# A change to a kernel

A Trainium2 kernel in Tile for eight cores. Each change is traced through the code before it is run; then its result is given, and at the end why.

## The inputs

From the reference program:

~~~python
D_MODEL = 1024
BATCH = 1
SEQ = 1024
DEPTH = 2
CTX_LEN = 256
GRID_W = 64
HGRN_HEADS = 8
HGRN_HEAD_DIM = D_MODEL // HGRN_HEADS
CHUNK = 64
CONV_WIDTH = 3
FFN_HIDDEN = ((8 * D_MODEL + 3 * 256 - 1) // (3 * 256)) * 256
N_HGRN_LAYERS = (DEPTH + 1) // 2
N_CONV_LAYERS = DEPTH // 2
N_MOD = 6
EPS = 1e-6
F_FLOOR = 1e-6
kernel_name = "hybrid_hgrn2_shortconv_dit_trunk"
_drawn_inputs = setup_float32
def setup_float32(seed: int = 0) -> dict:
    key = jax.random.key(0)
    ks = jax.random.split(key, 16)
    d = D_MODEL
    def nrm(k, shape, scale):
        return scale * jax.random.normal(k, shape, jnp.float32)
    return {
        "x": nrm(ks[0], (BATCH, SEQ, d), 1.0),
        "c": nrm(ks[1], (BATCH, d), 1.0),
        "ctx": nrm(ks[2], (BATCH, CTX_LEN, d), 1.0),
        "c_ctx": nrm(ks[3], (d,), 1.0),
        "ada_w": nrm(ks[4], (DEPTH, d, N_MOD * d), 0.5 * d ** -0.5),
        "ada_b": nrm(ks[5], (DEPTH, N_MOD * d), 0.01),
        "norm_w": 1.0 + nrm(ks[6], (DEPTH, 4, d), 0.05),
        "hgrn_w_in": nrm(ks[7], (N_HGRN_LAYERS, d, 5 * d), d ** -0.5),
        "hgrn_w_out": nrm(ks[8], (N_HGRN_LAYERS, d, d), d ** -0.5),
        "hgrn_gnorm": 1.0 + nrm(ks[9], (N_HGRN_LAYERS, HGRN_HEAD_DIM), 0.05),
        "hgrn_lb": 1.0 + nrm(ks[10], (N_HGRN_LAYERS, HGRN_HEADS * HGRN_HEAD_DIM), 0.5),
        "conv_w_in": nrm(ks[11], (N_CONV_LAYERS, d, 3 * d), d ** -0.5),
        "conv_w": nrm(ks[12], (N_CONV_LAYERS, CONV_WIDTH, d), CONV_WIDTH ** -0.5),
        "conv_w_out": nrm(ks[13], (N_CONV_LAYERS, d, d), d ** -0.5),
        "ffn_w_in": nrm(ks[14], (DEPTH, d, 2 * FFN_HIDDEN), d ** -0.5),
        "ffn_w_out": nrm(ks[15], (DEPTH, FFN_HIDDEN, d), FFN_HIDDEN ** -0.5),
    }
def setup_float32(seed=0):
    import zlib
    import numpy as np
    out = dict(_drawn_inputs(seed))
    spreads = {}
    factors = {'ctx': 37.297, 'c_ctx': 26.881, 'hgrn_gnorm': 8.731}
    for name, (base, spread) in spreads.items():
        noise = np.random.default_rng([zlib.crc32(name.encode()), seed]).standard_normal(out[name].shape)
        drawn = base * np.exp(spread * noise) if base else spread * noise
        out[name] = __import__('jax').numpy.asarray(drawn.astype(out[name].dtype))
    for name, factor in factors.items():
        out[name] = (out[name] * factor).astype(out[name].dtype)
    return out
def setup_inputs():
    return {k: jnp.asarray(v).astype(jnp.bfloat16) for k, v in setup_float32(0).items()}
~~~

## The kernel

This version passes the check below. Parts that the changes do not touch are left out, as marked.

~~~python
import numpy as np
import ml_dtypes
import concourse.bass as bass
import concourse.tile as tile
from concourse import mybir
from concourse.libnrt import PhysicalAddress, get_dma_mask_from_physical
A = mybir.AluOpType
AF = mybir.ActivationFunctionType
F32 = mybir.dt.float32
BF = mybir.dt.bfloat16
I32 = mybir.dt.int32
U8 = mybir.dt.uint8
ALL = [list(range(8))]
PSUM = bass.MemoryType.PSUM
EPS = 1e-6
def input_shard_spec():
    return {
        "ffn_w_out": (None, "hbm", None),
        "conv_w_out": (None, "hbm", None),
        "conv_w": (None, None, "hbm"),
    }
# ... lines 22 to 35 stand in the diff
    pc = tc.alloc_tile_pool(name="pc", bufs=1)
    pH = tc.alloc_tile_pool(name="pH", bufs=1, side="right")
    pA = tc.alloc_tile_pool(name="pA", bufs=1, side="right")
    a2a = pc.tile([128, 8, 128], BF, name="a2a")
# ... lines 40 to 55 stand in the diff
                me = arm.pa
                peer = PhysicalAddress(me.node_id, me.rid, me.pnc ^ 1)
                m = get_dma_mask_from_physical(me.phys, peer.phys)
                cc.remote_dma(dst, src, remote_sem=s, pid=peer.pnc, routing_id=peer.rid, dma_engine_mask=m)
            cc.wait_inc(s, 16, acquire=[acq])
        def newton(pool, ss, shape, n, tag):
            m = pool.tile(shape, F32, name=tag + "m", tag=tag + "m")
# ... lines 63 to 70 stand in the diff
                V.scalar_tensor_tensor(y[:], t[:], 1.5, y[:], A.add, A.mult)
# ... lines 72 to 113 stand in the diff
            if q < 2:
                dma(t[:], adaw[0][:, :, bass.ds(pid * 512 + 2048 + 256 * q, 256)])
# ... lines 116 to 121 stand in the diff
        ACT.activation(csig[:], tp[:, 0:16], AF.Sigmoid)
        scT = pA.tile([128, 2, 8], BF, name="scT")
        V.tensor_tensor(scT[:].rearrange("p a b -> p (a b)"), tp[:, 0:16], csig[:], A.mult)
        mp = mmt()
        for blk in range(2):
            for j in range(8):
                PE.matmul(mp[:, blk * 2:blk * 2 + 2], ada0[:, j, blk * 128:(blk + 1) * 128], scT[:, :, j],
                          start=(j == 0), stop=(j == 7))
        m1 = pA.tile([128, 2, 2], F32, name="m1")
        V.tensor_copy(m1[:].rearrange("p a b -> p (a b)"), mp[:, 0:4])
# ... lines 132 to 224 stand in the diff
                w = adc[blk // 2][:, j, (blk % 2) * 128:(blk % 2) * 128 + 128]
                PE.matmul(mp[:, blk:blk + 1], w, scT[:, 0, j:j + 1], start=(j == 0), stop=(j == 7))
        m2 = pH.tile([128, 10], F32, name="m2")
        V.tensor_copy(m2[:], mp[:, 0:10])
        s = cc.sems[next(semi)]
        inc = cc.remote_dma_broadcast_einops(G2[:], m2[:], remote_sem=s, repeat="R p a -> S p R a")
        cc.wait_inc(s, inc, acquire=[G2[:]])
        mL0 = pc.tile([128, 4, 8], F32, name="mL0")
        mL1 = pc.tile([128, 6, 8], F32, name="mL1")
        V.tensor_tensor(mL0[:].rearrange("p a b -> p (a b)").rearrange("p (r k) -> p r k", r=8), G2[:, :, 0:4],
                        ab[:, 16:48].rearrange("p (r k) -> p r k", r=8), A.add)
        V.tensor_tensor(mL1[:].rearrange("p a b -> p (a b)").rearrange("p (r k) -> p r k", r=8), G2[:, :, 4:10],
                        ab[:, 48:96].rearrange("p (r k) -> p r k", r=8), A.add)
# ... lines 238 to 242 left out
        for k, (g, n1, n2, sc, sh) in enumerate(spec):
            gw = pc.tile([128, 8], F32, name=f"gw{k}")
            V.tensor_tensor(gw[:], g, n1, A.mult)
            av = None
            if n2 is not None:
                av = pc.tile([128, 8], F32, name=f"av{k}")
                V.scalar_tensor_tensor(av[:], sc, 1.0, n2, A.add, A.mult)
            seq.append((gw, av, sh))
        xres = pc.tile([128, 8, 128], F32, name="xres")
        tp = tpt()
        for j in range(8):
            PE.transpose(tp[:, j * 128:(j + 1) * 128], xown[:, j * 128:(j + 1) * 128], ident[:])
# ... lines 255 to 358 stand in the diff
        ps.release()
        pH.release()
        pD = tc.alloc_tile_pool(name="pD", bufs=1, side="right", reuse_waits="tile")
        ps = tc.alloc_tile_pool(name="ps2", bufs=1, space=PSUM)
# ... lines 363 to 391 stand in the diff
                V.tensor_tensor(xo[:], xr, yg[:], A.add)
                tp = ps.tile([64, 1024], BF, name="tpf", tag="st", bufs=2)
                for j in range(8):
                    PE.transpose(tp[:, j * 128:(j + 1) * 128], xo[:, j, :], ident[:])
                xf = pD.tile([64, 1024], BF, name=f"xf{h}")
                ACT.activation(xf[:], tp[:], AF.Copy)
                s = cc.sems[next(semi)]
                inc = cc.remote_dma_broadcast_einops(fin[h][:], xf[:], remote_sem=s, repeat="R p f -> S p R f")
                cc.wait_inc(s, inc, acquire=[fin[h][:]])
                dma(outs[0][0].rearrange("(r h p) f -> h p r f", h=2, p=64)[h], fin[h][:])
# ... lines 402 to 420 stand in the diff
            for i in range(11):
                p = ps.tile([128, 2, 128], F32, name="f1", tag="f1", bufs=2)
                for g in range(2):
                    for j in range(8):
                        PE.matmul(p[:, g, :].rearrange("p (a b) -> p a b", a=2), win_t[j // 4][:, j % 4, g, i * 128:(i + 1) * 128],
                                  hc[:, :, j, :], start=(j == 0), stop=(j == 7))
# ... lines 427 to 438 stand in the diff
            V.memset(u[:], 0.0)
            us.append(u)
        def conv(h, stage):
            hc = hcs[stage][h]
            at = pD.tile([128, 4, 128], BF, name="ac", tag="ac", bufs=2)
            for i in range(4):
                p = ps.tile([128, 3, 2, 64], F32, name="f1", tag="f1", bufs=2)
                for g in range(3):
                    for j in range(8):
                        PE.matmul(p[:, g], cwin[:, j, g, i * 128:(i + 1) * 128],
                                  hc[:, :, j, :], start=(j == 0), stop=(j == 7))
                cs = pD.tile([128, 2, 64], F32, name="cs", tag="cs", bufs=2)
                ACT.activation(cs[:], p[:, 1], AF.Copy)
                u = us[i % 2]
                V.tensor_tensor(u[:, :, 1:65], cs[:], p[:, 2], A.mult)
                t = pD.tile([128, 2, 64], F32, name="ctmp", tag="ctmp", bufs=2)
                ACT.activation(t[:], u[:, :, 0:64], AF.Copy, scale=cvw[:, 0, i:i + 1])
# ... lines 456 to 489 stand in the diff
    pdr.release()
    pc.release()
~~~

## The check

Each version is built for the chip and then run in the instruction-level simulator with its race detector on. The run must end, and the outputs must be finite and agree with the reference within bounds. A version can fail by a data race, a semaphore race, a deadlock, NaN or inf, wrong values, a read of memory that it has not written, or a refusal by the build. The simulator fills memory that was never written with NaN and refuses most reads of bytes that still belong to an earlier tile. Tile gives a tile its slot at its first write; tiles of one tag take their slots in the order in which the code first writes them, while other ready work may be reordered; a deadlock over slots is found when the kernel is built. The race detector takes semaphore waits and drains, with what follows from them, as order. Queue order serves between TensorE's matmuls and transposes, except in the row-tile case below; on another engine it does not order a compute instruction's write after an earlier compute instruction's read, whatever the distance. It also counts as data races, when nothing orders them, two engines on one PSUM bank and 32-partition quadrant, reads included; two matmuls from different row tiles of one tiling mode into one bank and quadrant; and two Pool instructions in which different Q7 cores both read or both write the same 16 partitions, the cores being counted from each operand's start partition. A wait on an engine's compute instruction covers its earlier compute instructions. Most reads of SBUF or PSUM bytes last written under another tensor's name are refused, padding included.

## Change 1, to the kernel above

~~~diff
--- before.py
+++ after.py
@@ -22,14 +22,15 @@
 def kernel(tc, ins, outs):
     nc = tc.nc
     ident_np = np.eye(128, dtype=ml_dtypes.bfloat16)
-    mask_np = np.zeros((128, 7, 128), np.uint8)
-    ii = np.arange(128)
-    for l in range(7):
+    ii, tt = np.arange(128)[:, None] % 32, np.arange(256)[None, :] % 32
+    mask_np = np.zeros((128, 5, 256), np.uint8)
+    for l in range(5):
         b = 1 << l
-        mask_np[:, l, :] = ((ii[:, None] // (2 * b) == ii[None, :] // (2 * b))
-                            & (ii[:, None] // b != ii[None, :] // b))
+        mask_np[:, l, :] = (ii // (2 * b) == tt // (2 * b)) & (ii // b != tt // b)
+    dmask_np = (ii == tt).astype(ml_dtypes.bfloat16)
     ident_d = nc.inline_tensor(ident_np, "ident_c")
     mask_d = nc.inline_tensor(mask_np, "mask_c")
+    dmask_d = nc.inline_tensor(dmask_np, "dmask_c")
     pid = nc.sync.partition_id()
     par = pid % 2
     V, ACT, PE, PL = nc.vector, nc.scalar, nc.tensor, nc.gpsimd
@@ -40,16 +41,18 @@
     G1 = pc.tile([128, 8, 2, 2], F32, name="G1")
     G2 = pc.tile([128, 8, 10], F32, name="G2")
     hcs = [[pc.tile([128, 2, 8, 64], BF, name=f"hc{s}{h}") for h in range(2)] for s in range(3)]
-    yrs = [[pc.tile([128, 8, 64], BF, name=f"yr{s}{h}") for h in range(2)] for s in range(3)]
+    yrs = [[[pc.tile([128, 4, 64], BF, name=f"yr{s}{h}{k}") for k in range(2)] for h in range(2)] for s in range(3)]
+    hx = [pA.tile([128, 8, 4, 160], BF, name=f"hx{k}") for k in range(2)]
     pdr = tc.alloc_tile_pool(name="pdr", bufs=1, space=bass.MemoryType.DRAM)
     fin = [pdr.tile([64, 8, 1024], BF, name=f"fin{h}") for h in range(2)]
-    shared = [a2a[:], G1[:], G2[:]] + [t[:, 1] for p in hcs for t in p] + [t[:] for p in yrs for t in p] + [t[:] for t in fin]
+    shared = [a2a[:], G1[:], G2[:], hx[0][:], hx[1][:]] + [t[:, 1] for p in hcs for t in p] + [t[:] for p in yrs for q in p for t in q] + [t[:] for t in fin]
     ident = pc.tile([128, 128], BF, name="ident")
-    mask = pH.tile([128, 7, 128], U8, name="mask")
+    mask = pH.tile([128, 5, 256], U8, name="mask")
+    dmask = pH.tile([128, 256], BF, name="dmask")
     ones = pc.tile([128, 128], BF, name="ones")
     V.memset(ones[:], 1.0)
-    with tc.collective(replica_groups=ALL, shared_outs=shared, sems=20) as cc:
-        semi = iter(range(20))
+    with tc.collective(replica_groups=ALL, shared_outs=shared, sems=30) as cc:
+        semi = iter(range(30))
         def p2p(dst, src, acq):
             s = cc.sems[next(semi)]
             for arm in tc.SwitchCoreId([mybir.EngineType.Pool], n=128):
@@ -63,8 +66,7 @@
             V.tensor_scalar(m[:], ss, 1.0 / n, EPS, A.mult, A.add)
             t = pool.tile(shape, F32, name=tag + "t", tag=tag + "t")
             y = pool.tile(shape, F32, name=tag + "y", tag=tag + "y")
-            V.tensor_scalar(t[:].bitcast(I32), m[:].bitcast(I32), 1, None, A.logical_shift_right)
-            V.tensor_scalar(y[:].bitcast(I32), t[:].bitcast(I32), -1, 0x5f3759df, A.mult, A.add)
+            V.tensor_scalar(y[:].bitcast(I32), m[:].bitcast(I32), -0.5, 0x5f3759df, A.mult, A.add)
             for _ in range(2):
                 V.scalar_tensor_tensor(t[:], y[:], -0.5, y[:], A.mult, A.mult)
                 V.tensor_tensor(t[:], t[:], m[:], A.mult)
@@ -72,42 +74,48 @@
             return y
         ps = tc.alloc_tile_pool(name="ps1", bufs=1, space=PSUM)
         def mmt():
-            return ps.tile([128, 512], F32, name="mm", tag="mm", bufs=4)
+            return ps.tile([128, 512], F32, name="mm", tag="mm", bufs=3)
+        def sct(n=64):
+            return ps.tile([128, 8, n], F32, name="sc", tag="sc", bufs=2)
         def tpt():
-            return ps.tile([128, 1024], BF, name="tp", tag="tp", bufs=2)
-        dma = nc.sync.dma_start
+            return ps.tile([128, 1024], BF, name="tp", tag="tp", bufs=3)
+        DEPTH = 3
+        issued = []
+        def dma(out, in_):
+            i = nc.sync.dma_start(out, in_)
+            i = getattr(i, "ins", i)
+            if len(issued) >= DEPTH:
+                tc.add_manual_dep(i, issued[-DEPTH].name, mybir.DependencyInfo(
+                    mybir.DependencyClass.Sync, mybir.DependencyReason.DATA), reason="pace")
+            issued.append(i)
+        pdma = nc.gpsimd.dma_start
+        sdma = nc.sync.dma_start
         cr = pA.tile([16, 128], BF, name="cr")
-        dma(cr[0:8, :], ins["c"][0].rearrange("(j p) -> j p", p=128))
-        dma(cr[8:16, :], ins["c_ctx"][:].rearrange("(j p) -> j p", p=128))
-        dma(ident[:], ident_d[:, :])
+        sdma(cr[0:8, :], ins["c"][0].rearrange("(j p) -> j p", p=128))
+        sdma(cr[8:16, :], ins["c_ctx"][:].rearrange("(j p) -> j p", p=128))
+        xown = pH.tile([128, 1024], BF, name="xown")
+        sdma(xown[:], ins["x"][0, bass.ds(pid * 128, 128), :])
         ada0 = pA.tile([128, 8, 256], BF, name="ada0")
         adaw = [ins["ada_w"][l].rearrange("(j p) f -> p j f", p=128) for l in range(2)]
-        dma(ada0[:], adaw[0][:, :, bass.ds(pid * 256, 256)])
-        xts = []
-        for i in range(2):
-            t = pA.tile([128, 1024], BF, name=f"ct{i}")
-            dma(t[:], ins["ctx"][0, i * 128:(i + 1) * 128, :])
-            xts.append(t)
-        for i in range(8):
-            t = pA.tile([128, 1024], BF, name=f"xt{i}")
-            dma(t[:], ins["x"][0, i * 128:(i + 1) * 128, :])
-            xts.append(t)
+        sdma(ada0[:], adaw[0][:, :, bass.ds(pid * 256, 256)])
+        cown = pA.tile([32, 1024], BF, name="cown")
+        sdma(cown[:], ins["ctx"][0, bass.ds(pid * 32, 32), :])
+        pdma(ident[:], ident_d[:, :])
         nwr = pA.tile([64, 128], BF, name="nwr")
-        dma(nwr[:], ins["norm_w"].rearrange("l n (j p) -> (l n j) p", p=128))
+        pdma(nwr[:], ins["norm_w"].rearrange("l n (j p) -> (l n j) p", p=128))
         abr = pA.tile([96, 128], BF, name="abr")
-        dma(abr[:], ins["ada_b"].rearrange("l (j p) -> (l j) p", p=128))
+        pdma(abr[:], ins["ada_b"].rearrange("l (j p) -> (l j) p", p=128))
+        W = [pA.tile([128, 8, 128], BF, name=f"W{t}") for t in range(5)]
+        win = ins["hgrn_w_in"][0].rearrange("(j p) f -> p j f", p=128)
+        for t in (2, 0, 3):
+            dma(W[t][:], win[:, :, bass.ds(t * 1024 + pid * 128, 128)])
         cvr = pA.tile([13, 128], BF, name="cvr")
-        dma(cvr[0:12, :], ins["conv_w"][0].rearrange("w (j p) -> (w j) p", p=128))
-        dma(cvr[12:13, :], ins["hgrn_gnorm"][:, :])
-        W = pA.tile([128, 8, 5, 128], BF, name="W")
-        win = ins["hgrn_w_in"][0].rearrange("(j p) f -> p j f", p=128)
-        for t in (2, 3, 0, 1, 4):
-            dma(W[:, :, t, :], win[:, :, bass.ds(t * 1024 + pid * 128, 128)])
-        dma(mask[:], mask_d[:, :, :])
-        xown = pH.tile([128, 1024], BF, name="xown")
-        dma(xown[:], ins["x"][0, bass.ds(pid * 128, 128), :])
-        wout = pc.tile([128, 8, 1024], BF, name="wout", tag="wout")
-        dma(wout[:], ins["hgrn_w_out"][0].rearrange("(j p) f -> p j f", p=128))
+        pdma(cvr[0:12, :], ins["conv_w"][0].rearrange("w (j p) -> (w j) p", p=128))
+        pdma(cvr[12:13, :], ins["hgrn_gnorm"][:, :])
+        pdma(mask[:], mask_d[:, :, :])
+        pdma(dmask[:], dmask_d[:, :])
+        for t in (1, 4):
+            dma(W[t][:], win[:, :, bass.ds(t * 1024 + pid * 128, 128)])
         adc = []
         for q in range(5):
             t = pA.tile([128, 8, 256], BF, name=f"adc{q}", tag="adc", bufs=2)
@@ -116,6 +124,24 @@
             else:
                 dma(t[:], adaw[1][:, :, bass.ds(pid * 768 + 256 * (q - 2), 256)])
             adc.append(t)
+        wout = pc.tile([128, 8, 1024], BF, name="wout", tag="wout")
+        wo_d = ins["hgrn_w_out"][0].rearrange("(j p) f -> p j f", p=128)
+        for q in range(4):
+            dma(wout[:, 2 * q:2 * q + 2, :], wo_d[:, 2 * q:2 * q + 2, :])
+        def fin_load(l, q, pool, tag):
+            t = pool.tile([128, 4, 2, 1408], BF, name=f"fi{l}{q}", tag=tag)
+            w = ins["ffn_w_in"][l].rearrange("(j p) f -> p j f", p=128)
+            for j in range(4):
+                for g in range(2):
+                    dma(t[:, j, g, :], w[:, 4 * q + j, bass.ds(par * 1408 + g * 2816, 1408)])
+            return t
+        def ffn_out_load(l, pool, tag):
+            t = pool.tile([128, 11, 1024], BF, name=f"fo{l}", tag=tag)
+            w = ins["ffn_w_out"][l].rearrange("(j p) f -> p j f", p=128)
+            for k in range(0, 11, 2):
+                dma(t[:, k:min(11, k + 2), :], w[:, k:min(11, k + 2), :])
+            return t
+        f0in = [fin_load(0, q, pc, f"fA{q}") for q in range(2)]
         tp = tpt()
         PE.transpose(tp[:, 0:16], cr[:, :], ident[0:16, 0:16])
         csig = pA.tile([128, 16], F32, name="csig")
@@ -132,93 +158,200 @@
         s = cc.sems[next(semi)]
         inc = cc.remote_dma_broadcast_einops(G1[:], m1[:], remote_sem=s, repeat="R p a b -> S p R a b")
         cc.wait_inc(s, inc, acquire=[G1[:]])
+        ssx = pA.tile([128, 2], F32, name="ssx")
+        V.memset(ssx[:], 1.0)
+        junk = pA.tile([128, 1024], BF, name="junk")
+        junk2 = pA.tile([32, 1024], BF, name="junk2")
+        ACT.activation(junk[:], xown[:], AF.Square, accum_out=ssx[:, 0:1])
+        V.scalar_tensor_tensor(junk2[:], cown[:], 1.0, cown[:], A.mult, A.mult, accum_out=ssx[0:32, 1:2])
+        r = newton(pA, ssx[:], [128, 2], 1024.0, "nx")
+        xn = pA.tile([128, 1024], BF, name="xn")
+        V.tensor_scalar(xn[:], xown[:], r[:, 0:1], None, A.mult)
+        cn = pA.tile([32, 1024], BF, name="cn")
+        V.tensor_scalar(cn[:], cown[:], r[0:32, 1:2], None, A.mult)
         tp = tpt()
         PE.transpose(tp[:, 0:64], nwr[:, :], ident[0:64, 0:64])
         PE.transpose(tp[:, 64:160], abr[:, :], ident[0:96, 0:96])
-        PE.transpose(tp[:, 160:173], cvr[:, :], ident[0:13, 0:13])
-        cst = pc.tile([128, 173], F32, name="cst")
-        V.tensor_copy(cst[:], tp[:, 0:173])
+        cst = pc.tile([128, 160], F32, name="cst")
+        V.tensor_copy(cst[:], tp[:, 0:160])
         nw = cst[:, 0:64].rearrange("p (l n j) -> p l n j", l=2, n=4)
         ab = cst[:, 64:160]
-        cvw = cst[:, 160:172].rearrange("p (w j) -> p w j", w=3)
-        gn = cst[:, 172:173]
         mod1 = pH.tile([128, 2, 16], F32, name="mod1")
         aS = pH.tile([128, 2, 8], F32, name="aS")
         for c in range(2):
             V.tensor_tensor(mod1[:, c, :], G1[:].rearrange("p r a b -> p (r a) b")[:, :, c], ab[:, 0:16], A.add)
             V.scalar_tensor_tensor(aS[:, c, :], mod1[:, c, 8:16], 1.0, nw[:, 0, 0, :], A.add, A.mult)
-        ssx = pA.tile([128, 10], F32, name="ssx")
-        junk = pA.tile([128, 1024], BF, name="junk")
-        junk2 = pA.tile([128, 1024], BF, name="junk2")
-        rsx = []
-        for g0, g1 in ((0, 2), (2, 6), (6, 10)):
-            for i in range(g0, g1):
-                if i % 2 == 0:
-                    ACT.activation(junk[:], xts[i][:], AF.Square, accum_out=ssx[:, i:i + 1])
-                else:
-                    V.scalar_tensor_tensor(junk2[:], xts[i][:], 1.0, xts[i][:], A.mult, A.mult,
-                                           accum_out=ssx[:, i:i + 1])
-            r = newton(pA, ssx[:, g0:g1], [128, g1 - g0], 1024.0, f"nx{g0}")
-            for i in range(g0, g1):
-                V.tensor_scalar(xts[i][:], xts[i][:], r[:, i - g0:i - g0 + 1], None, A.mult)
-        hT = pA.tile([128, 8, 1280], BF, name="hT")
-        def evac(k, dst, src, a, sh):
-            if k % 2 == 0:
-                ACT.activation(dst, src, AF.Identity, bias=sh, scale=a)
-            else:
-                V.tensor_scalar(dst, src, a, sh, A.mult, A.add)
-        for jg in range(2):
-            tp = tpt()
+        ho = [pA.tile([128, 4, 160], BF, name=f"ho{k}") for k in range(2)]
+        tx = tpt()
+        tcx = tpt()
+        for j in range(8):
+            PE.transpose(tx[:, j * 128:(j + 1) * 128], xn[:, j * 128:(j + 1) * 128], ident[:])
+            PE.transpose(tcx[:, j * 32:(j + 1) * 32], cn[:, j * 128:(j + 1) * 128], ident[0:32, 0:32])
+        for k in range(2):
             for j4 in range(4):
-                j = jg * 4 + j4
-                for i in range(2):
-                    PE.transpose(tp[:, j4 * 256 + i * 128:j4 * 256 + i * 128 + 128], xts[i][:, j * 128:(j + 1) * 128], ident[:])
-            for j4 in range(4):
-                j = jg * 4 + j4
-                evac(j, hT[:, j, 0:256], tp[:, j4 * 256:(j4 + 1) * 256], aS[:, 1, j:j + 1], mod1[:, 1, j:j + 1])
-        for j in range(8):
-            tp = tpt()
-            for i in range(8):
-                PE.transpose(tp[:, i * 128:(i + 1) * 128], xts[2 + i][:, j * 128:(j + 1) * 128], ident[:])
-            evac(j, hT[:, j, 256:1280], tp[:], aS[:, 0, j:j + 1], mod1[:, 0, j:j + 1])
+                j = 4 * k + j4
+                V.tensor_scalar(ho[k][:, j4, 32:160], tx[:, j * 128:(j + 1) * 128], aS[:, 0, j:j + 1], mod1[:, 0, j:j + 1],
+                                A.mult, A.add)
+                ACT.activation(ho[k][:, j4, 0:32], tcx[:, j * 32:(j + 1) * 32], AF.Identity, bias=mod1[:, 1, j:j + 1],
+                               scale=aS[:, 1, j:j + 1])
+            s = cc.sems[next(semi)]
+            inc = cc.remote_dma_broadcast_einops(hx[k][:], ho[k][:], remote_sem=s, repeat="R p a b -> S p R a b")
+            cc.wait_inc(s, inc, acquire=[hx[k][:]])
         F = [pH.tile([128, 1280], F32, name=f"F{d}") for d in range(2)]
         K = [pH.tile([128, 1280], BF, name=f"K{d}") for d in range(2)]
         Q = [pH.tile([128, 1024], BF, name=f"Q{d}") for d in range(2)]
         q0 = pH.tile([128, 1024], BF, name="q0")
         vt = pH.tile([128, 10, 128], BF, name="vt")
         gs = pH.tile([128, 8, 128], BF, name="gs")
-        def proj(t, lo, hi):
+        def tok(j, n):
+            h = hx[j // 4]
+            return h[:, :, j % 4, 0:32] if n == 0 else h[:, 4 * n - 4:4 * n, j % 4, 32:160]
+        def tchunk(j, i):
+            h = hx[j // 4]
+            return h[:, 4 * i:4 * i + 4, j % 4, 0:32] if i < 2 else h[:, i - 2, j % 4, 32:160]
+        def proj_mm(p, t, n, j0, j1):
+            for j in range(j0, j1):
+                PE.matmul(p[:, 0:256] if n == 0 else p[:], W[t][:, j, :], tok(j, n), start=(j == 0), stop=(j == 7))
+        cols = [(0, 256), (256, 768), (768, 1280)]
+        def gate_evac(p, d, n):
+            lo, hi = cols[n]
+            ACT.activation(F[d][:, lo:hi], p[:, 0:hi - lo], AF.Sigmoid)
+            ACT.activation(K[d][:, lo:hi], p[:, 0:hi - lo], AF.Sigmoid, scale=-1.0)
+            V.tensor_scalar(F[d][:, lo:hi], F[d][:, lo:hi], 1e-6, None, A.max)
+        pz = [mmt() for _ in range(3)]
+        pq = [sct()[:].rearrange("p a b -> p (a b)") for _ in range(2)]
+        zo = (1, 2, 0)
+        for j0 in (0, 4):
+            for n in zo[:2]:
+                proj_mm(pz[n], 2, n, j0, j0 + 4)
+            for n in range(2):
+                proj_mm(pq[n], 0, n + 1, j0, j0 + 4)
+            proj_mm(pz[0], 2, 0, j0, j0 + 4)
+        for n in zo[:2]:
+            gate_evac(pz[n], 0, n)
+        for n in range(2):
+            ACT.activation(q0[:, 512 * n:512 * n + 512], pq[n], AF.Copy, scale=128.0 ** -0.5)
+        gate_evac(pz[0], 0, 0)
+        for n in zo:
             p = mmt()
-            for j in range(8):
-                PE.matmul(p[:, 0:hi - lo], W[:, j, t, :], hT[:, j, lo:hi], start=(j == 0), stop=(j == 7))
-            return p
+            proj_mm(p, 3, n, 0, 8)
+            gate_evac(p, 1, n)
+        def filler_v():
+            for i0 in (0, 4, 8):
+                n = min(4, 10 - i0)
+                p = mmt()
+                for i in range(n):
+                    for j in range(8):
+                        PE.matmul(p[:, i * 128:(i + 1) * 128], tchunk(j, i0 + i), W[1][:, j, :],
+                                  start=(j == 0), stop=(j == 7))
+                ACT.activation(vt[:, i0:i0 + n, :].rearrange("p a b -> p (a b)"), p[:, 0:n * 128], AF.Copy)
+                yield
+        def filler_g():
+            for i0 in (0, 4):
+                p = mmt()
+                for i in range(4):
+                    for j in range(8):
+                        PE.matmul(p[:, i * 128:(i + 1) * 128], tchunk(j, 2 + i0 + i), W[4][:, j, :],
+                                  start=(j == 0), stop=(j == 7))
+                sg = pA.tile([128, 512], BF, name="sgq", tag="sgq", bufs=2)
+                ACT.activation(sg[:], p[:], AF.Sigmoid)
+                V.tensor_tensor(gs[:, i0:i0 + 4, :].rearrange("p a b -> p (a b)"), p[:], sg[:], A.mult)
+                yield
+        def fillers():
+            yield from filler_v()
+            yield from filler_g()
+        fill = fillers()
+        P = pH.tile([128, 8, 128], BF, name="P")
+        Pc = pH.tile([128, 256], BF, name="Pc")
+        Pd = pH.tile([128, 256], BF, name="Pd")
+        def blocks(lhs, rhs, view=None):
+            t = sct(32)
+            for c in range(8):
+                for q in range(4):
+                    o = c * 128 + q * 32
+                    ov, rv = t[q * 32:(q + 1) * 32, c, :], rhs[:, o:o + 32]
+                    if view is not None:
+                        ov, rv = view(ov), view(rv)
+                    PE.matmul(ov, lhs[:, 256 + o:256 + o + 32], rv, start=True, stop=True)
+            return t[:].rearrange("p a b -> p (a b)")
         for d in range(2):
-            for lo, hi in ((0, 256), (256, 768), (768, 1280)):
-                p = proj(2 + d, lo, hi)
-                ACT.activation(F[d][:, lo:hi], p[:, 0:hi - lo], AF.Sigmoid)
-                ACT.activation(K[d][:, lo:hi], p[:, 0:hi - lo], AF.Sigmoid, scale=-1.0)
-                V.tensor_scalar(F[d][:, lo:hi], F[d][:, lo:hi], 1e-6, None, A.max)
+            V.tensor_tensor(Q[d][:], q0[:], F[d][:, 256:], A.mult)
+            t = blocks(K[d], q0)
             if d == 0:
-                for n in range(2):
-                    p = proj(0, 256 + 512 * n, 768 + 512 * n)
-                    ACT.activation(q0[:, 512 * n:512 * n + 512], p[:], AF.Copy, scale=128.0 ** -0.5)
-        for i0 in (0, 4, 8):
-            n = min(4, 10 - i0)
+                ACT.activation(Pc[:], t, AF.Copy)
+            else:
+                V.tensor_tensor(Pd[:], t, dmask[:], A.mult)
+        T = [F[d][:, 256:] for d in range(2)]
+        RC = [pH.tile([128, 256], F32, name=f"RC{d}") for d in range(2)]
+        one1 = pH.tile([128, 1], F32, name="one1")
+        V.memset(one1[:], 1.0)
+        KT = [pH.tile([128, 10, 128], BF, name=f"KT{d}") for d in range(2)]
+        S0 = [None, None]
+        for l in range(7):
+            b = 1 << l
+            Tn = []
+            for d in range(2):
+                def vw(a, k=1 - d, b=b):
+                    return a.rearrange("p (n two b) -> p n two b", two=2, b=b)[:, :, k, :]
+                if l < 5:
+                    t = blocks(K[d], Q[d], vw)
+                    V.copy_predicated(vw(Pc[:]), vw(mask[:, l, :]), vw(t))
+                elif l == 5:
+                    t = sct(32)
+                    for c in range(8):
+                        for q in (d, d + 2):
+                            o = c * 128 + q * 32
+                            o2 = c * 128 + (q ^ 1) * 32
+                            PE.matmul(t[q * 32:(q + 1) * 32, c, :], K[d][:, 256 + o:256 + o + 32], Q[d][:, o2:o2 + 32],
+                                      start=True, stop=True)
+                    for q in (d, d + 2):
+                        ACT.activation(P[q * 32:(q + 1) * 32, :, (q ^ 1) * 32:(q ^ 1) * 32 + 32],
+                                       t[q * 32:(q + 1) * 32, :, :], AF.Copy)
+                else:
+                    t = sct(64)
+                    for c in range(8):
+                        o, o2 = c * 128 + d * 64, c * 128 + (1 - d) * 64
+                        PE.matmul(t[d * 64:(d + 1) * 64, c, :], K[d][:, 256 + o:256 + o + 64], Q[d][:, o2:o2 + 64],
+                                  start=True, stop=True)
+                    ACT.activation(P[d * 64:(d + 1) * 64, :, (1 - d) * 64:(1 - d) * 64 + 64], t[d * 64:(d + 1) * 64, :, :], AF.Copy)
+                n = 1024 // (2 * b)
+                tv = T[d].rearrange("p (n two) -> p n two", two=2)
+                qv, kv = vw(Q[d][:]), vw(K[d][:, 256:], d)
+                V.tensor_tensor(qv, qv, tv[:, :, d:d + 1].to_broadcast([128, n, b]), A.mult)
+                PL.tensor_tensor(kv, kv, tv[:, :, 1 - d:2 - d].to_broadcast([128, n, b]), A.mult)
+                tn = pH.tile([128, n], F32, name=f"T{l}{d}")
+                V.tensor_tensor(tn[:], tv[:, :, 0], tv[:, :, 1], A.mult)
+                Tn.append(tn[:])
+            T = Tn
+            next(fill, None)
+            if l in (1, 2):
+                d = l - 1
+                if d == 0:
+                    V.tensor_tensor_scan(RC[0][:, ::-1], F[0][:, 255::-1], one1[:].to_broadcast([128, 256]), 1.0, A.mult, A.mult)
+                    V.tensor_tensor(K[0][:, 0:255], K[0][:, 0:255], RC[0][:, 1:256], A.mult)
+                else:
+                    V.tensor_tensor_scan(RC[1][:], F[1][:, 0:256], one1[:].to_broadcast([128, 256]), 1.0, A.mult, A.mult)
+                    V.tensor_tensor(K[1][:, 1:256], K[1][:, 1:256], RC[1][:, 0:255], A.mult)
+        for d in range(2):
+            tp = tpt()
+            for i in range(2):
+                PE.transpose(tp[:, i * 128:(i + 1) * 128], K[d][:, i * 128:(i + 1) * 128], ident[:])
+            ACT.activation(KT[d][:, 0:2, :].rearrange("p a b -> p (a b)"), tp[:, 0:256], AF.Copy)
             p = mmt()
-            for i in range(n):
-                for j in range(8):
-                    PE.matmul(p[:, i * 128:(i + 1) * 128], hT[:, j, (i0 + i) * 128:(i0 + i + 1) * 128], W[:, j, 1, :],
-                              start=(j == 0), stop=(j == 7))
-            ACT.activation(vt[:, i0:i0 + n, :].rearrange("p a b -> p (a b)"), p[:, 0:n * 128], AF.Copy)
-        for i0 in (0, 4):
-            p = mmt()
-            for i in range(4):
-                for j in range(8):
-                    PE.matmul(p[:, i * 128:(i + 1) * 128], hT[:, j, (2 + i0 + i) * 128:(3 + i0 + i) * 128], W[:, j, 4, :],
-                              start=(j == 0), stop=(j == 7))
-            sg = pA.tile([128, 512], F32, name="sgq", tag="sgq", bufs=2)
-            ACT.activation(sg[:], p[:], AF.Sigmoid)
-            V.tensor_tensor(gs[:, i0:i0 + 4, :].rearrange("p a b -> p (a b)"), p[:], sg[:], A.mult)
+            for i in range(2):
+                PE.matmul(p[:, 0:128], KT[d][:, i, :], vt[:, i, :], start=(i == 0), stop=(i == 1))
+            S0[d] = pH.tile([128, 128], F32, name=f"S0{d}")
+            ACT.activation(S0[d][:], p[:, 0:128], AF.Copy)
+        V.tensor_tensor(Pc[:], Pc[:], Pd[:], A.add)
+        Pcv = Pc[:].rearrange("p (a b) -> p a b", a=8)
+        for q in range(4):
+            PL.tensor_copy(P[q * 32:(q + 1) * 32, :, q * 32:(q + 1) * 32], Pcv[q * 32:(q + 1) * 32])
+        tp = tpt()
+        PE.transpose(tp[:, 0:13], cvr[:, :], ident[0:13, 0:13])
+        cst2 = pc.tile([128, 13], F32, name="cst2")
+        V.tensor_copy(cst2[:], tp[:, 0:13])
+        cvw = cst2[:, 0:12].rearrange("p (w j) -> p w j", w=3)
+        gn = cst2[:, 12:13]
         mp = mmt()
         for blk in range(10):
             for j in range(8):
@@ -255,104 +388,52 @@
         ACT.activation(xres[:].rearrange("p a b -> p (a b)"), tp[:], AF.Copy)
         pA.release()
         pB = tc.alloc_tile_pool(name="pB", bufs=1, reuse_waits="tile")
-        def ffn_out_load(l, pool, tag):
-            t = pool.tile([128, 11, 1024], BF, name=f"fo{l}", tag=tag)
-            w = ins["ffn_w_out"][l].rearrange("(j p) f -> p j f", p=128)
-            dma(t[:, 0:6, :], w[:, 0:6, :])
-            dma(t[:, 6:11, :], w[:, 6:11, :])
-            return t
-        def fin_load(l, q, pool, tag):
-            t = pool.tile([128, 4, 2, 1408], BF, name=f"fi{l}{q}", tag=tag)
-            w = ins["ffn_w_in"][l].rearrange("(j p) f -> p j f", p=128)
-            for g in range(2):
-                dma(t[:, :, g, :], w[:, 4 * q:4 * q + 4, bass.ds(par * 1408 + g * 2816, 1408)])
-            return t
-        f0in = [fin_load(0, q, pB, f"fA{q}") for q in range(2)]
         f0out = ffn_out_load(0, pB, "f0out")
-        P = pH.tile([128, 8, 128], BF, name="P")
-        ksum = pH.tile([128, 1024], BF, name="ksum")
-        PL.tensor_tensor(ksum[:], K[0][:, 256:], K[1][:, 256:], A.add)
+        Sb = [[None] * 8, [None] * 8]
+        orders = (list(range(8)), list(range(7, -1, -1)))
+        dSs = []
         for d in range(2):
-            V.tensor_tensor(Q[d][:], q0[:], F[d][:, 256:], A.mult)
-        for h in range(2):
-            p = mmt()
-            for c in range(4):
-                cc_ = (4 * h + c) * 128
-                PE.matmul(p[:, c * 128:(c + 1) * 128], ksum[:, cc_:cc_ + 128], q0[:, cc_:cc_ + 128], start=True, stop=True)
-            ACT.activation(P[:, 4 * h:4 * h + 4, :].rearrange("p a b -> p (a b)"), p[:], AF.Copy)
-        T = F
-        for l in range(7):
-            b = 1 << l
-            sp = [mmt() for _ in range(2)]
+            tp = tpt()
+            for i in range(8):
+                PE.transpose(tp[:, i * 128:(i + 1) * 128], K[d][:, 256 + i * 128:256 + (i + 1) * 128], ident[:])
+            ACT.activation(KT[d][:, 2:10, :].rearrange("p a b -> p (a b)"), tp[:], AF.Copy)
+        S = [S0[0], S0[1]]
+        for k in range(8):
             for d in range(2):
-                for c in range(8):
-                    ov = sp[c // 4][:, (c % 4) * 128:(c % 4) * 128 + 128].rearrange("p (n two b) -> p n two b", two=2, b=b)[:, :, 1 - d, :]
-                    qv = Q[d][:, c * 128:(c + 1) * 128].rearrange("p (n two b) -> p n two b", two=2, b=b)[:, :, 1 - d, :]
-                    PE.matmul(ov, K[d][:, (c + 2) * 128:(c + 3) * 128], qv, start=True, stop=True)
-            for h in range(2):
-                V.copy_predicated(P[:, 4 * h:4 * h + 4, :], mask[:, l:l + 1, :].to_broadcast([128, 4, 128]),
-                                  sp[h][:].rearrange("p (a b) -> p a b", a=4))
-            Tn = []
-            for d in range(2):
-                n = 1280 // (2 * b)
-                tv = T[d][:].rearrange("p (n two) -> p n two", two=2)
-                qv = Q[d][:].rearrange("p (n two b) -> p n two b", two=2, b=b)[:, :, 1 - d, :]
-                kv = K[d][:].rearrange("p (n two b) -> p n two b", two=2, b=b)[:, :, d, :]
-                nq = 1024 // (2 * b)
-                V.tensor_tensor(qv, qv, tv[:, n - nq:, d:d + 1].to_broadcast([128, nq, b]), A.mult)
-                PL.tensor_tensor(kv, kv, tv[:, :, 1 - d:2 - d].to_broadcast([128, n, b]), A.mult)
-                tn = pH.tile([128, n], F32, name=f"T{l}{d}", tag=f"T{l}{d}")
-                V.tensor_tensor(tn[:], tv[:, :, 0], tv[:, :, 1], A.mult)
-                Tn.append(tn)
-            T = Tn
-        Sb = [[None] * 10, [None] * 10]
-        KT = [pH.tile([128, 10, 128], BF, name=f"KT{d}") for d in range(2)]
-        for d, order in ((0, list(range(10))), (1, [1, 0] + list(range(9, 1, -1)))):
-            for g0, g1 in ((0, 2), (2, 10)):
-                tp = tpt()
-                for i in range(g0, g1):
-                    PE.transpose(tp[:, (i - g0) * 128:(i - g0 + 1) * 128], K[d][:, i * 128:(i + 1) * 128], ident[:])
-                ACT.activation(KT[d][:, g0:g1, :].rearrange("p a b -> p (a b)"), tp[:, 0:(g1 - g0) * 128], AF.Copy)
-        for d, order in ((0, list(range(10))), (1, [1, 0] + list(range(9, 1, -1)))):
-            S = None
-            for k in range(9):
-                c = order[k]
-                if k % 4 == 0:
-                    dp = mmt()
-                dS = dp[:, (k % 4) * 128:(k % 4) * 128 + 128]
-                PE.matmul(dS, KT[d][:, c, :], vt[:, c, :], start=True, stop=True)
-                Sn = pH.tile([128, 128], F32, name=f"S{d}", tag=f"S{d}", bufs=2)
-                if S is None:
-                    V.tensor_copy(Sn[:], dS)
-                else:
-                    V.scalar_tensor_tensor(Sn[:], S[:], T[d][:, c:c + 1], dS, A.mult, A.add)
-                S = Sn
-                nx = order[k + 1]
-                if nx >= 2:
-                    sb = pH.tile([128, 128], BF, name=f"Sb{d}{nx}")
-                    PL.tensor_copy(sb[:], S[:])
-                    Sb[d][nx] = sb
-        op = [ps.tile([128, 512], F32, name="o", tag="o", bufs=2) for _ in range(2)]
+                c = orders[d][k]
+                sb = pH.tile([128, 128], BF, name=f"Sb{d}{c}")
+                PL.tensor_copy(sb[:], S[d][:])
+                Sb[d][c] = sb
+                if k < 7:
+                    if k % 4 == 0:
+                        dSs = (dSs + [None, None])[-2:] if d == 0 else dSs
+                        dSs[d] = mmt()
+                    dS = dSs[d][:, (k % 4) * 128:(k % 4) * 128 + 128]
+                    PE.matmul(dS, KT[d][:, c + 2, :], vt[:, c + 2, :], start=True, stop=True)
+                    Sn = pH.tile([128, 128], F32, name=f"S{d}", tag=f"S{d}", bufs=2)
+                    V.scalar_tensor_tensor(Sn[:], S[d][:], T[d][:, c:c + 1], dS, A.mult, A.add)
+                    S[d] = Sn
         sso = pH.tile([128, 8], F32, name="sso")
         junk3 = pH.tile([128, 128], BF, name="junk3")
         og = pH.tile([128, 8, 128], BF, name="og")
-        for c in range(8):
-            o = op[c // 4][:, (c % 4) * 128:(c % 4) * 128 + 128]
-            PE.matmul(o, P[:, c, :], vt[:, c + 2, :], start=True, stop=False)
-            PE.matmul(o, Q[0][:, c * 128:(c + 1) * 128], Sb[0][c + 2][:], start=False, stop=False)
-            PE.matmul(o, Q[1][:, c * 128:(c + 1) * 128], Sb[1][c + 2][:], start=False, stop=True)
-        for c in range(8):
-            o = op[c // 4][:, (c % 4) * 128:(c % 4) * 128 + 128]
-            ACT.activation(junk3[:], o, AF.Square, accum_out=sso[:, c:c + 1])
-        ro = newton(pH, sso[:], [128, 8], 128.0, "no")
-        for c in range(8):
-            o = op[c // 4][:, (c % 4) * 128:(c % 4) * 128 + 128]
-            V.scalar_tensor_tensor(og[:, c, :], o, ro[:, c:c + 1], gs[:, c, :], A.mult, A.mult)
-        tp = tpt()
-        for c in range(8):
-            PE.transpose(tp[:, c * 128:(c + 1) * 128], og[:, c, :], ident[:])
+        tpo = None
         ogT = pH.tile([128, 8, 128], BF, name="ogT")
-        ACT.activation(ogT[:].rearrange("p a b -> p (a b)"), tp[:], AF.Copy, scale=gn)
+        tpo = tpt()
+        for gi, grp in enumerate(((3, 4, 2, 5), (1, 6, 0, 7))):
+            op = ps.tile([128, 512], F32, name="o", tag="tp", bufs=3)
+            for k, c in enumerate(grp):
+                o = op[:, k * 128:(k + 1) * 128]
+                PE.matmul(o, P[:, c, :], vt[:, c + 2, :], start=True, stop=False)
+                PE.matmul(o, Q[0][:, c * 128:(c + 1) * 128], Sb[0][c][:], start=False, stop=False)
+                PE.matmul(o, Q[1][:, c * 128:(c + 1) * 128], Sb[1][c][:], start=False, stop=True)
+                ACT.activation(junk3[:], o, AF.Square, accum_out=sso[:, 4 * gi + k:4 * gi + k + 1])
+            ro = newton(pH, sso[:, 4 * gi:4 * gi + 4], [128, 4], 128.0, f"no{gi}")
+            for k, c in enumerate(grp):
+                o = op[:, k * 128:(k + 1) * 128]
+                V.scalar_tensor_tensor(og[:, c, :], o, ro[:, k:k + 1], gs[:, c, :], A.mult, A.mult)
+            for k, c in enumerate(grp):
+                PE.transpose(tpo[:, c * 128:(c + 1) * 128], og[:, c, :], ident[:])
+        ACT.activation(ogT[:].rearrange("p a b -> p (a b)"), tpo[:], AF.Copy, scale=gn)
         s = cc.sems[next(semi)]
         inc = cc.remote_dma_broadcast_einops(a2a[:], ogT[:], remote_sem=s, rearrange="R p S f -> S p R f")
         cc.wait_inc(s, inc, acquire=[a2a[:]])
@@ -363,29 +444,36 @@
         cwin = pD.tile([128, 8, 3, 512], BF, name="cwin")
         cw = ins["conv_w_in"][0].rearrange("(j p) f -> p j f", p=128)
         for g in range(3):
-            dma(cwin[:, :, g, :], cw[:, :, bass.ds(g * 1024 + par * 512, 512)])
+            for q in range(2):
+                dma(cwin[:, 4 * q:4 * q + 4, g, :], cw[:, 4 * q:4 * q + 4, bass.ds(g * 1024 + par * 512, 512)])
+        cwo = pc.tile([128, 4, 1024], BF, name="cwo", tag="wout")
+        cwo_d = ins["conv_w_out"][0].rearrange("(j p) f -> p j f", p=128)
+        for q in range(2):
+            dma(cwo[:, 2 * q:2 * q + 2, :], cwo_d[:, 2 * q:2 * q + 2, :])
         f1in = [fin_load(1, 0, pD, "f1in0")]
-        cwo = pc.tile([128, 4, 1024], BF, name="cwo", tag="wout")
-        dma(cwo[:], ins["conv_w_out"][0].rearrange("(j p) f -> p j f", p=128))
         def ypt():
-            return ps.tile([128, 8, 2, 64], F32, name="y", tag="y", bufs=2)
+            return [ps.tile([128, 4, 2, 64], F32, name="y", tag="y", bufs=4) for _ in range(2)]
         def act_t(name, dt=F32):
             return pD.tile([128, 8, 64], dt, name=name, tag=name, bufs=2)
         def bc(v):
             return v.unsqueeze(2).to_broadcast([128, 8, 64])
-        def rms(src, tag):
+        def rms(srcs, tag):
             sq = act_t("sq", BF)
-            ACT.activation(sq[:], src, AF.Square)
             st = ps.tile([128, 64], F32, name="st", tag="st", bufs=2)
-            for j in range(8):
-                PE.matmul(st[:], ones[:], sq[:, j, :], start=(j == 0), stop=(j == 7))
+            n = 8 // len(srcs)
+            for k, src in enumerate(srcs):
+                ACT.activation(sq[:, k * n:(k + 1) * n], src, AF.Square)
+                for j in range(k * n, k * n + n):
+                    PE.matmul(st[:], ones[:], sq[:, j, :], start=(j == 0), stop=(j == 7))
             return newton(pD, st[:], [128, 64], 1024.0, tag)
-        def chain(h, stage, ysum):
+        def chain(h, stage, ys):
             gw, av, sh = seq[stage]
             xr = xres[:, :, h * 64:(h + 1) * 64]
             yg = act_t("yg")
-            V.tensor_tensor(yg[:], ysum, bc(gw[:]), A.mult)
-            r = rms(ysum, f"na{h}")
+            E = V if stage == 0 else PL
+            for k in range(2):
+                E.tensor_tensor(yg[:, 4 * k:4 * k + 4], ys[k], gw[:, 4 * k:4 * k + 4].unsqueeze(2).to_broadcast([128, 4, 64]), A.mult)
+            r = rms(ys, f"na{h}")
             V.tensor_tensor(yg[:], yg[:], r[:].unsqueeze(1).to_broadcast([128, 8, 64]), A.mult)
             if stage == 3:
                 xo = act_t("xo", BF)
@@ -402,19 +490,28 @@
                 return
             V.tensor_tensor(xr, xr, yg[:], A.add)
             t = act_t("xa")
-            r = rms(xr, f"nb{h}")
-            V.tensor_tensor(t[:], xr, bc(av[:]), A.mult)
+            PL.tensor_tensor(t[:], xr, bc(av[:]), A.mult)
+            r = rms([xr], f"nb{h}")
             V.tensor_tensor(t[:], t[:], r[:].unsqueeze(1).to_broadcast([128, 8, 64]), A.mult)
             hc = hcs[stage][h]
             V.tensor_tensor(hc[:, 0], t[:], bc(sh), A.add)
             p2p(hc[:, 1], hc[:, 0], hc[:, 1])
-        def partial(h, stage, yp):
-            ys = act_t("ys", BF)
-            ACT.activation(ys[:], yp[:, :, 1, :], AF.Copy)
-            p2p(yrs[stage][h][:], ys[:], yrs[stage][h][:])
+        def outproj(h, stage, wo_t, at, n):
+            yp = ypt()
             ysum = act_t("ysum")
-            V.tensor_tensor(ysum[:], yp[:, :, 0, :], yrs[stage][h][:], A.add)
-            return ysum
+            for k in range(2):
+                for j in range(4):
+                    for i in range(n):
+                        jo = 4 * k + j
+                        PE.matmul(yp[k][:, j].rearrange("p a b -> p (a b)"), wo_t[:, i, jo * 128:(jo + 1) * 128], at[:, i, :],
+                                  start=(i == 0), stop=(i == n - 1))
+                ys = pD.tile([128, 4, 64], BF, name="ys", tag="ys", bufs=4)
+                ACT.activation(ys[:], yp[k][:, :, 1, :], AF.Copy)
+                yr = yrs[stage][h][k]
+                p2p(yr[:], ys[:], yr[:])
+            for k in range(2):
+                V.tensor_tensor(ysum[:, 4 * k:4 * k + 4], yp[k][:, :, 0, :], yrs[stage][h][k][:], A.add)
+            return [ysum[:, 0:4], ysum[:, 4:8]]
         def ffn(h, stage, win_t, wo_t):
             hc = hcs[stage][h]
             at = pD.tile([128, 11, 128], BF, name="at", tag="at", bufs=2)
@@ -427,12 +524,7 @@
                 sg = pD.tile([128, 128], F32, name="sg", tag="sg", bufs=2)
                 ACT.activation(sg[:], p[:, 0, :], AF.Silu)
                 V.tensor_tensor(at[:, i, :], sg[:], p[:, 1, :], A.mult)
-            yp = ypt()
-            for jo in range(8):
-                for i in range(11):
-                    PE.matmul(yp[:, jo].rearrange("p a b -> p (a b)"), wo_t[:, i, jo * 128:(jo + 1) * 128], at[:, i, :],
-                              start=(i == 0), stop=(i == 10))
-            return yp
+            return outproj(h, stage, wo_t, at, 11)
         us = []
         for k in range(2):
             u = pD.tile([128, 2, 66], F32, name=f"u{k}")
@@ -456,34 +548,26 @@
                 V.scalar_tensor_tensor(t[:], u[:, :, 1:65], cvw[:, 1, i:i + 1], t[:], A.mult, A.add)
                 V.scalar_tensor_tensor(t[:], u[:, :, 2:66], cvw[:, 2, i:i + 1], t[:], A.mult, A.add)
                 V.tensor_tensor(at[:, i, :].rearrange("p (a b) -> p a b", a=2), t[:], p[:, 0], A.mult)
-            yp = ypt()
-            for jo in range(8):
-                for i in range(4):
-                    PE.matmul(yp[:, jo].rearrange("p a b -> p (a b)"), cwo[:, i, jo * 128:(jo + 1) * 128], at[:, i, :],
-                              start=(i == 0), stop=(i == 3))
-            return yp
+            return outproj(h, stage, cwo, at, 4)
         yp = ypt()
-        yv = yp[:].rearrange("p j a b -> p j (a b)")
         for jo in range(8):
             for h in range(8):
-                PE.matmul(yv[:, jo], wout[:, h, jo * 128:(jo + 1) * 128], a2a[:, h, :], start=(h == 0), stop=(h == 7))
+                PE.matmul(yp[jo // 4][:, jo % 4].rearrange("p a b -> p (a b)"), wout[:, h, jo * 128:(jo + 1) * 128], a2a[:, h, :],
+                          start=(h == 0), stop=(h == 7))
         for h in range(2):
-            ysum = act_t("ysum")
-            ACT.activation(ysum[:], yp[:, :, h, :], AF.Copy)
-            chain(h, 0, ysum[:])
+            chain(h, 0, [yp[0][:, :, h, :], yp[1][:, :, h, :]])
         for stage in range(1, 4):
             for h in range(2):
                 if stage == 1:
-                    yp = ffn(h, 0, f0in, f0out)
+                    ys = ffn(h, 0, f0in, f0out)
                 elif stage == 2:
-                    yp = conv(h, 1)
+                    ys = conv(h, 1)
                 else:
                     if h == 0:
-                        f1in.append(fin_load(1, 1, pB, "fA0"))
-                        f1out = ffn_out_load(1, pB, "fA1")
-                    yp = ffn(h, 2, f1in, f1out)
-                ysum = partial(h, stage - 1, yp)
-                chain(h, stage, ysum[:])
+                        f1in.append(fin_load(1, 1, pc, "fA0"))
+                        f1out = ffn_out_load(1, pc, "fA1")
+                    ys = ffn(h, 2, f1in, f1out)
+                chain(h, stage, ys)
         ps.release()
         pD.release()
         pB.release()
~~~

### Trace

1. The diff in order.
 - Constants: `mask_np` becomes (128,5,256) and `dmask` is new.
 - Shared buffers: `yrs` is split by k, `hx` is new in pA, and `sems=30`.
 - `newton`: one seed instruction instead of two.
 - PSUM tags: mm 3, sc 2, tp 3.
 - Loads: `dma` is paced with DEPTH 3, and `pdma` and `sdma` are added. `W` is split, and `f0in` moves to pc.
 - Front end: each core normalises its 128 tokens and 32 context rows, then broadcasts `ho`.
 - Projections are interleaved, and fillers run between the levels.
 - Levels: 32-token blocks into `Pc`, `P` and `T`. Scans produce the context state `S0`.
 - Pool copies `Pc` into the diagonal blocks of `P`.
 - State chain and output groups use tags mm and tp.
 - Tail: `ypt` gives two banks, `outproj` sends two halves, and Pool takes some multiplies.

2. Are there enough semaphores? G1 1, hx 2, G2 1, a2a 1, `hc` 3·2 = 6, `yrs` 3·2·2 = 12, fin 2: 25 of 30. Each is used once, so no wait meets another transfer's increment.

3. PSUM space. ps1 has 3+2+3 = 8 banks; `o` shares tag tp at 2048 B. ps2 has y 4, f1 2, st 2 = 8. In the output groups the tp tag is first written as op0, tpo, op1: three slots, none of which must free another. `pz` takes three mm slots after `mp` is copied to `m1`.

4. SBUF while pA lives, per partition.
 - pc: a2a 2048, G1 128, G2 320, hcs 12288, yrs 6144, ident and ones 512, wout 16384, fA 45056, cst 640, cst2 64, mL 320, gw and av 224, xres 4096 = 88224.
 - pH: xown, mask, dmask, mod1, aS 4032; F 10240; K 5120; Q 4096; q0, vt, gs, P 8704; Pc, Pd 1024; RC 2048; one1 32; KT 5120; T 8128; S0 1024; m2 64; Sb 4096; S 2048; sso, junk3, og, ogT 4384; newton 192 = 60352.
 - pA: hx 20480, ada0 4096, W 10240, adc 8192, cown 2048, small rows 1024, csig to ssx 160, junks 4096, nx 96, xn and cn 4096, ho 2560, sgq 2048 = 59136.
 
 The total is 207712 against about 208 KiB, so it fits. Later pB 22528 and pD of about 84.5 KB stay below that.

5. Can pacing close a cycle? `adc2` waits for the `adc0` slot, whose last readers are the `mp` matmuls for G2. Those need `scT` and weights loaded earlier. `wout` and `f0in` queue behind the adc loads and are read later. `cwo` waits for the readers of `wout`, which need a2a and no later paced load; `f1in0` behind it is needed only in stage 3. No cycle appears.

6. Does the seed `-0.5` on an I32 view break? The Trainium skill (VectorE scalar operands) says immediates are fp32 and integer operands are converted. Rounding costs some tens of units in a seed accurate to a few percent, and two Newton steps follow. Closed.

7. Who writes `hx`? `ho` columns 0:32 come from ACT and 32:160 from V, for every j4 0..3. The broadcast fills all eight R, and `wait_inc` acquires. `tok(j,0)` is 8·32 = 256 columns; n=1 takes ranks 0..3, n=2 ranks 4..7. `tchunk(9)` takes rank 7. The 3-D `rhs` goes to a flat 2-D output with equal counts; the lines show no rule against it.

8. Is every byte of `P` written? l=5: d=0 gives rows q=0,2 and columns q^1; d=1 gives q=1,3. l=6: rows 0..63 with columns 64..127, and the reverse. The diagonal 32-blocks come from `Pc`. `Pc` starts full by an ACT copy; the masks cover every off-diagonal cell at l=0..4, and `Pd` adds the second diagonal. For l<5 only the written view `vw(t)` of the PSUM tile is read. At l=5 ACT reads only quadrants d and d+2, which were written. Closed.

9. Row tiles: `blocks` contracts over 128 partitions, so every matmul uses the full row range and only column tiles differ. Each is a complete group. Closed.

10. State recurrence. `RC[0][i]` is the product of F from i to 255, and K[0] takes entry i+1; direction 1 mirrors it. `T` after l=6 has eight columns. k=0 d=0 reads `S0[0]`; k=3 uses bank column 384; at k=4 `dSs` is renewed; k=7 only copies. Sound.

11. The new Pool copies: `PL.tensor_copy(P[q * 32:(q + 1) * 32, ...], Pcv[q * 32:(q + 1) * 32])`. The detector counts cores from each operand's start partition. At q=1 core 0 handles partitions 32..47 and core 1 handles 48..63; at q=3 core 0 handles 96..111. Among the four copies the partitions are disjoint. Their neighbours, however, start at partition 0 and are 128 wide: the l=6 `PL.tensor_tensor(kv, kv, ...)`, where core 2 reads and writes 32..47, and afterwards `PL.tensor_copy(sb[:], S[d][:])`, where core 2 also reads and writes 32..47.

12. Does some wait order them? The q copies wait for the V add of `Pc` and `Pd`. That add follows `copy_predicated` at l=4, behind PE work that read K after Pool's l=3. Later V products at l=5 and l=6 touch Q and T, not K from Pool. The context transposes read K columns 0:256, which Pool never writes. So nothing printed makes the copies wait for Pool's l=6 instructions. On the other side, the first `sb` copies (k=0) read `S0`, written by ACT, whose inputs are context K and `vt`; no wait on the q copies. The G2 send waits for `m2`, from V and PE. A return wait on Pool first arises when the two-slot `S` tag is reused, after those copies.

13. Could queue order serve? The Trainium skill's GPSIMD page says consecutive Pool instructions are no barrier between Q7 cores. The check counts different cores both reading or both writing the same 16 partitions, whatever the bytes. These pairs share no bytes. The pair at q=1 therefore remains unordered.

14. Tail: `E` is V at stage 0, where the operand is in PSUM, and PL afterwards on the SBUF `ysum`, full width from partition 0. Legal.

15. Ranking: the arithmetic, space, slots and semaphores close. The quadrant-start Pool copies beside full-width Pool work stand open on every schedule, since either order leaves them without a wait. The forecast is a data race there; the doubt is whether the build adds an unseen wait between Pool instructions.

Verdict before the run: it fails with a data race (chance of passing: 36 in 100).

### Result

The version was refused by the build.

~~~text
AssertionError: matmul: the stationary operand (lhsT) lowers to [[5120, 128], [640, 4], [1, 32]], which must be a [K, M] pattern with exactly one free dimension (got 3 dims including the partition dim); slice or rearrange lhsT so its free dims merge (the compiler back end: "RHS AP can only have one free dimension")
~~~

## Trying a fix

The build refuses the matmul because its stationary operand lowers to two free dimensions that do not merge. The pattern [[5120, 128], [640, 4], [1, 32]] is a slice of `hx[k]`, shaped [128, 8, 4, 160]: a row holds 8·4·160 = 5120 elements, one rank 4·160 = 640, and the slice takes four ranks of 32 context columns. `tchunk(j, i)` returns it for i < 2, and `filler_v` passes it as `lhsT` for `vt` chunks 0 and 1. The added `tchunk` line sets the refusal off. Each run of 32 ends 608 elements before the next, so no rearrange merges them. A repair can supply 128 adjacent columns per j. Packing them locally keeps the broadcast layout and moving operands. `junk` and `xn` hold 1024 bf16 each and are finished before `filler_v`. Chunks from 2 up use one rank's adjacent 128 columns, and the other printed stationary operands have one free dimension.

~~~diff
--- before.py
+++ after.py
@@ -207,7 +207,9 @@
             h = hx[j // 4]
             return h[:, :, j % 4, 0:32] if n == 0 else h[:, 4 * n - 4:4 * n, j % 4, 32:160]
+        cpk = (junk, xn)
         def tchunk(j, i):
-            h = hx[j // 4]
-            return h[:, 4 * i:4 * i + 4, j % 4, 0:32] if i < 2 else h[:, i - 2, j % 4, 32:160]
+            if i < 2:
+                return cpk[i][:, j * 128:(j + 1) * 128]
+            return hx[j // 4][:, i - 2, j % 4, 32:160]
         def proj_mm(p, t, n, j0, j1):
             for j in range(j0, j1):
@@ -238,4 +240,8 @@
             gate_evac(p, 1, n)
         def filler_v():
+            for k in range(2):
+                for i in range(2):
+                    V.tensor_copy(cpk[i][:].rearrange("p (j r c) -> p j r c", j=8, r=4)[:, 4 * k:4 * k + 4],
+                                  hx[k][:, 4 * i:4 * i + 4, :, 0:32].rearrange("p r a c -> p a r c"))
             for i0 in (0, 4, 8):
                 n = min(4, 10 - i0)
~~~

Each context operand becomes one run of 128 columns, with token order rank, then column, as before. The copies add no SBUF, and Tile orders them after the square, the transposes and the arrival of `hx`. Their three free dimensions are a small risk. The larger one is the hidden fault of steps 11 to 13: the quadrant-start Pool copies into `P` share partitions across cores with full-width Pool work, with no visible wait. That makes a data race more likely than a pass. Chance of passing: 24 in 100.

The patched version passed the check.

The run confirms the cause: with chunks 0 and 1 packed, the build accepts every matmul and the check passes; the patched version was not run on a chip. The patch cures the fault for the check and keeps the whole change, at the price of four Vector copies that must follow the last uses of `junk` and `xn`. The race that the forecast held more likely than a pass was not reported. Another place to mend, not tried here, is the layout of `hx`, with the context columns of all ranks side by side for each j.

## Why change 1 failed

The rule that decides the case stands in the message: lhsT must lower to a [K, M] pattern with exactly one free dimension. Nothing printed before the run states it. The slices of `tok`, in the moving place, have two free dimensions and were accepted. Before the change the rule was met by `hT[:, j, (i0 + i) * 128:(i0 + i + 1) * 128]`, in which the context tokens lay side by side.

On a chip. The build refuses this version, so no program exists and nothing reaches a chip.

The trace in hindsight. Step 7 went wrong. It took `tchunk` only as far as "`tchunk(9)` takes rank 7" and checked the 3-D operand only as `rhs`. It never ran `tchunk(0)`, nor noted that `tchunk` stands in the lhsT place in `filler_v`. "The lines show no rule against it" closed the point on the absence of a rule.

Steps 11 to 13 and 15 forecast a race between the quadrant-start Pool copies and full-width Pool work. The patched version keeps those lines and passed, so the check reported no race there. "On every schedule" was unsupported: step 12 did not establish what order the build gives the Pool instructions, so the conclusion of step 13, that the pair at q=1 remains unordered, was not established either.

To carry over. When a change re-lays a buffer that feeds matmuls, write out the lowered pattern of each slice in the stationary place, on every branch of its helper: it must merge to one free dimension, while the moving operand here was accepted with two.
